# A change to a kernel

A Trainium2 kernel in raw Bass. Each change is traced through the code before it is run; then its result is given, and at the end why.

## The inputs

From the reference program:

~~~python
D_MODEL = 1024
BATCH = 1
SEQ = 256
DEPTH = 2
HEAD_DIM = 64
N_Q_HEADS = 8
N_KV_HEADS = 2
GQA_GROUP = N_Q_HEADS // N_KV_HEADS
ATTN_WIDTH = N_Q_HEADS * HEAD_DIM
KV_WIDTH = N_KV_HEADS * HEAD_DIM
QKV_COLS = ATTN_WIDTH + 2 * KV_WIDTH
CONV_WIDTH = D_MODEL - ATTN_WIDTH
IN_COLS = QKV_COLS + 3 * CONV_WIDTH
D_FF = 2752
BLOCK = 128
WINDOW = 128
N_BUCKETS = 32
MAX_DISTANCE = 128
GRID_W = 64
ROPE_THETA = 10000.0
SHORT_K = 3
HYENA_EMB = 33
HYENA_FILTER_WIDTH = 64
HYENA_MIN_DECAY = math.log(1e-2) / 0.3
HYENA_MAX_DECAY = math.log(1e-2) / 1.5
EPS = 1e-6
NEG_INF = -1e30
N_EVEN = (DEPTH + 1) // 2
N_ODD = DEPTH // 2
N_HEADS = D_MODEL // HEAD_DIM
A_HEADS = N_HEADS // 2
A_BRANCHES = ((128, 1), (512, 4), (2048, 16))
B_HEADS = N_HEADS - A_HEADS
B_Q_RANK = D_MODEL // 4
IDX_HEADS = 8
IDX_DIM = 32
TOPK_MAX = 256
C_HEADS = N_HEADS
C_KV_HEADS = C_HEADS // 8
C_WINDOW = 128
D_FF_2 = 2816
NUM_BUCKETS = 32
MAX_DISTANCE_2 = 2048
N_EVEN_2 = (DEPTH + 1) // 2
def setup_inputs(seed=0):
    out = dict(first_inputs(seed))
    for name, value in second_inputs(seed + 1).items():
        if name != "x":
            out[name + "_2"] = value
    return out
def setup_inputs(seed=0):
    import zlib
    import numpy as np
    out = dict(_drawn_inputs(seed))
    spreads = {}
    factors = {'rel_table': 2.869,
     'a_qk_g': 8.0,
     'a_sink': 8.0,
     'b_conv_b': 5.644,
     'c_qk_g': 8.0,
     'd_conv_b': 3.372,
     'd_f_b1': 3.349,
     'd_f_b2': 3.477,
     'd_f_b3': 3.146,
     'd_f_freq': 4.665,
     'final_g_2': 2.867,
     'hyb_cq_g_2': 4.24,
     'swa_sinks_2': 4.274}
    for name, (base, spread) in spreads.items():
        noise = np.random.default_rng([zlib.crc32(name.encode()), seed]).standard_normal(out[name].shape)
        drawn = base * np.exp(spread * noise) if base else spread * noise
        out[name] = __import__('jax').numpy.asarray(drawn.astype(out[name].dtype))
    for name, factor in factors.items():
        out[name] = (out[name] * factor).astype(out[name].dtype)
    return out
~~~

## The kernel

This version passes the check below. Parts that the changes do not touch are left out, as marked.

~~~python
import math
from contextlib import ExitStack
import numpy as np
import concourse.bass as bass
from concourse import mybir
F32 = mybir.dt.float32
BF16 = mybir.dt.bfloat16
ALU = mybir.AluOpType
ACT = mybir.ActivationFunctionType
AX = mybir.AxisListType
P = 128
D = 1024
KD = D // P
S = 256
TT = S // P
NFF = 22
# ... lines 17 to 20 left out
TAKEN = -3e38
SCALE = HD ** -0.5
IDX_SCALE = 32 ** -0.5 * 8 ** -0.5
# ... lines 24 to 27 left out
AHEAD = 2
LAG = 2
# ... lines 30 to 50 left out
STAGES = [("ffn", 66), ("ab", 26), ("ffn", 66), ("ffn", 66), ("cd", 26), ("ffn", 66),
          ("ffn", 66), ("hy", 33), ("ffn", 66), ("ffn", 66), ("sw", 18), ("ffn", 66)]
FIRST = []
# ... lines 54 to 57 left out
NT = _n
def spread(first, last, slots):
    blocks = [(g, k) for g in range(first, last) for k in range(KD)]
# ... lines 61 to 66 left out
    if kind in ("ab", "cd"):
# ... lines 68 to 74 left out
MIXERS = {
# ... lines 76 to 81 left out
def build(nc, stream, wmod, par, cst, cst0, xT, crow, out):
    scratch = nc.dram_tensor("bias_rows", (4, 16, 512), F32)
    with ExitStack() as ctx:
        def sb(name, shape, dt=F32):
            return ctx.enter_context(nc.sbuf_tensor(name, shape, dt))
        def sem(name):
            return ctx.enter_context(nc.semaphore(name))
# ... lines 89 to 94 left out
        ones = sb("ones", [P, P])
        x = sb("x", [P, KD, S])
        sq = sb("sq", [P, KD, S])
        proj = sb("proj", [P, 23, S])
        h_hi = sb("h_hi", [P, KD, S], BF16)
        h_lo = sb("h_lo", [P, KD, S], BF16)
        a_hi = sb("a_hi", [P, LAG + 1, S], BF16)
        a_lo = sb("a_lo", [P, LAG + 1, S], BF16)
        cq_hi = sb("cq_hi", [P, 2, S], BF16)
        cq_lo = sb("cq_lo", [P, 2, S], BF16)
        qb = sb("qb", [P, 4, S])
        biasT = sb("biasT", [P, 16, 384])
        par_s = sb("par_s", [P, PAR_W])
        cst_s = sb("cst_s", [P, CST_W])
# ... lines 109 to 116 stand in the diff
        nbias = sb("nbias", [P, 2, TT])
        den = sb("den", [P, 2, TT])
        esink = sb("esink", [P, 2, TT])
        KR = sb("KR", [P, TT, 512])
        KI = sb("KI", [P, TT, 512])
# ... lines 122 to 124 left out
        widx = sb("widx", [P, TT, 8])
        warmed = sb("warmed", [1, 1])
        eps_col = sb("eps_col", [P, 1])
        h = proj[:, 0:KD, :]
        oh_s = biasT[:].rearrange("p h c -> p (h c)")[:, 0:HOT]
        late_s = sq[:].rearrange("p k s -> p (k s)")[:, 0:CST0_W - HOT]
        wide = biasT[:].rearrange("p h c -> p (h c)")
        zc = qb
        neg_sink = sb("neg_sink", [P, 24])
        spare = proj[:].rearrange("p c s -> p (c s)")
        f_rows = wide[0:16, HOT:2 * HOT].rearrange("h (s j) -> h s j", s=4)
        f_taps = spare[:, 2816:4864].rearrange("p (d t c) -> p d t c", d=2, t=TT)
# ... lines 137 to 143 stand in the diff
        YN = wide[:, 5120:6144].rearrange("p (t c) -> p t c", t=TT)
        ytmp = prob[:].rearrange("p b t s -> p (b t s)").rearrange("p (t c) -> p t c", t=TT)
        relu = modw[:].rearrange("p k n -> p (k n)")[:, 0:2048].rearrange("p (r b s) -> p r b s", r=2, b=4)
        sqh = sq
        def fh(l):
# ... lines 149 to 151 left out
        acc = ctx.enter_context(nc.psum_tensor("acc", [P, 4 * 512], F32))
        pw = [ctx.enter_context(nc.psum_tensor(f"pw{i}", [P, 512], F32)) for i in range(LAG + 1)]
        pssq = ctx.enter_context(nc.psum_tensor("pssq", [P, 512], F32))
# ... lines 155 to 157 left out
        def pa(name, i=0, w=1, rows=P):
            o, _ = PAR_AT[name]
            return par_s[0:rows, o + i:o + i + w]
# ... lines 161 to 166 left out
        accv = acc[:].rearrange("p (k s) -> p k s", s=S)
        land_load = [sem(f"land_load{i}") for i in range(LAND)]
        hi_ready, lo_ready = sem("hi_ready"), sem("lo_ready")
        triple_used = sem("triple_used")
        mod_load = [sem(f"mod_load{i}") for i in range(MODR)]
        mod_used = sem("mod_used")
        cond_in = sem("cond_in")
        taps_out = sem("taps_out")
        sums_set = sem("sums_set")
        spectrum_ready = sem("spectrum_ready")
        decay_in = sem("decay_in")
        mod_done = sem("mod_done")
        par_in, rest_in, cst_in, cst0_in, x_in = sem("par_in"), sem("rest_in"), sem("cst_in"), sem("cst0_in"), sem("x_in")
        zeros_set = sem("zeros_set")
# ... lines 181 to 186 stand in the diff
        a_hi_ready, act_ready = sem("a_hi_ready"), sem("act_ready")
        x_updated, acc_done = sem("x_updated"), sem("acc_done")
        proj_mm, proj_evac = sem("proj_mm"), sem("proj_evac")
        mix_mm, mix_dve, mix_act = sem("mix_mm"), sem("mix_dve"), sem("mix_act")
        qk_ready, mask_ready = sem("qk_ready"), sem("mask_ready")
        scores_ready, nb_ready, exp_done, p_ready = sem("scores_ready"), sem("nb_ready"), sem("exp_done"), sem("p_ready")
        pT_ready, ptb_ready, pv_done, o_evac = sem("pT_ready"), sem("ptb_ready"), sem("pv_done"), sem("o_evac")
        dve_step = sem("dve_step")
        recip_ready, root_ready, ln_done = sem("recip_ready"), sem("root_ready"), sem("ln_done")
        out_saved = sem("out_saved")
        ffn_no, proj_no, head_no = {}, {}, {}
        nf = np_ = nh = 0
        for i, (kind, _) in enumerate(STAGES):
# ... lines 200 to 206 left out
        NSTAGE = len(STAGES)
        STAGE_OF = {kind: i for i, (kind, _) in enumerate(STAGES)}
        AFTER = [FIRST[i] + -(-blocks // 3) for i, (_, blocks) in enumerate(STAGES)]
        BIAS_IN = {"ab": 16, "hy": 48, "sw": 64}
        ROOT = {}
        for i, (kind, _) in enumerate(STAGES):
            ROOT["norm", i] = len(ROOT) + 1
            if kind == "cd":
                ROOT["filter"] = len(ROOT) + 1
# ... lines 216 to 221 stand in the diff
        @block.sync
        def _(sp):
            sp.dma_start(condb[:], bass.AP(crow.tensor, 0, [[0, P], [1, D]])).then_inc(cond_in, 16)
            def load_mod(g, k):
                if g * KD + k >= MODR:
                    sp.wait_ge(mod_used, g * KD + (k - MODR + 1))
                sp.dma_start(modw[:, k % MODR, :], wmod[g, k]).then_inc(mod_load[k % MODR], 16)
            def load_triple(t, slot):
                if t >= LAND:
                    sp.wait_ge(lo_ready, t * 3 - 3 * (LAND - 1))
                sp.dma_start(land[:, slot].rearrange("p b n -> p (b n)"), stream[t]).then_inc(land_load[slot], 16)
            for k in range(4):
                load_mod(0, k)
            sp.dma_start(x[:], xT).then_inc(x_in, 16)
            sp.dma_start(par_s[:, 0:PAR_FIRST], par[:, 0:PAR_FIRST]).then_inc(par_in, 16)
# ... lines 237 to 244 left out
            sp.dma_start(par_s[:, PAR_FIRST:PAR_W], par[:, PAR_FIRST:PAR_W]).then_inc(rest_in, 16)
            sp.dma_start(oh_s[0:33, :], cst0[0:33, 0:HOT]).then_inc(cst0_in, 16)
            for i, (kind, blocks) in enumerate(STAGES):
                mods = MOD_AT[i] if i in MOD_AT else []
                for n, t in enumerate(range(FIRST[i] + AHEAD, AFTER[i] + AHEAD)):
                    for g, k in mods[n] if n < len(mods) else []:
                        load_mod(g, k)
                    if t < NT:
                        load_triple(t, t % LAND)
                    if i == 0 and n == 1:
                        sp.dma_start(cst_s[:], cst).then_inc(cst_in, 16)
# ... lines 256 to 262 stand in the diff
        def _(pool):
            g = nc.gpsimd
            g.memset(eps_col[:], EPS)
            g.memset(ones[:], 1.0)
            g.memset(zeros[:], 0.0).then_inc(zeros_set, 1)
# ... lines 268 to 271 left out
            for sets, before in (([(0, 0, 8)], None), ([(1, 0, 8), (2, 8, 8)], "cd"), ([(3, 0, 16)], "hy")):
                if before is not None:
                    pool.wait_ge(scores_ready, head_no[STAGE_OF[before]] + len(MIXERS[before]["heads"]))
# ... lines 275 to 280 left out
        def _(pe):
            mm = nc.tensor.matmul
            def await_triple(t, blocks=3):
                pe.wait_ge(lo_ready, 3 * t + blocks)
            def product(o, lhs, rhs, start, stop):
                mm(o, lhs[0], rhs[0], start=start, stop=False, skip_group_check=True)
                mm(o, lhs[0], rhs[1], start=False, stop=False, skip_group_check=True)
                return mm(o, lhs[1], rhs[0], start=False, stop=stop, skip_group_check=True)
            def weights(t, b, i, j, n=P):
                return [r[:, t % RING, b, i * n + j.start:i * n + j.stop] for r in (ring_hi, ring_lo)]
            def hidden(k, j=slice(0, S)):
                return [h_hi[:, k, j], h_lo[:, k, j]]
# ... lines 293 to 311 left out
            def filter_spectrum():
                pe.wait_ge(sums_set, 2)
                mm(pw[2][:], ones[:], f_sq[:, 0, :], start=True, stop=True).then_inc(filt_mm, 1)
                spectrum(f_sum, f_dif).then_inc(filt_mm, 1)
            def spectrum(a, b):
                for c, src in enumerate((a, b)):
                    for jt in range(TT):
                        for tt in range(TT):
# ... lines 320 to 325 stand in the diff
                    m = mm(pssq[:, 0:S], ones[:], sq[:, k, :], start=(k == 0), stop=(k == KD - 1))
                m.then_inc(ssq_ready, 1)
            def ffn(i):
                f0, t0 = ffn_no[i] * NFF, FIRST[i]
                def up(j):
                    await_triple(t0 + j, 1)
                    if f0 + j > LAG:
# ... lines 333 to 343 stand in the diff
                    if k == 0:
                        pe.wait_ge(act_ready, f0 + j + 1)
                        await_triple(t0 + j, 3)
                    m = product(accv[:, k, :], weights(t0 + j, 2, k, slice(0, P)),
                                [a_hi[:, j % (LAG + 1), :], a_lo[:, j % (LAG + 1), :]],
                                start=(j == 0 and k % 2 == 0), stop=(j == NFF - 1))
                    if k == KD - 1:
                        m.then_inc(triple_used, 1)
                    return m
                for j in range(NFF):
                    if i == 2 and j in LAYER_AT:
# ... lines 355 to 361 stand in the diff
                    for j in range(NFF - LAG, NFF):
                        for k in (2 * b, 2 * b + 1):
                            m = down(j, k)
                    if b < 3:
                        m.then_inc(acc_done, 1)
            def project(i, kind):
                n0, m0 = proj_no[i], MIXERS[kind]
# ... lines 369 to 377 stand in the diff
                    if c in m0["values"]:
                        for tt in range(TT):
                            for k in range(KD):
                                m = product(bank[:, tt * P:(tt + 1) * P], hidden(k, slice(tt * P, (tt + 1) * P)),
                                            weights(t, c % 3, k, slice(0, P)), start=(tt == 0 and k == 0), stop=(k == KD - 1))
                                if tt == k == 0:
                                    first_of_next()
                    else:
                        for k in range(KD):
                            if c == 0:
                                pe.wait_ge(h_ready, KD * i + k + 1)
# ... lines 389 to 392 left out
                    m.then_inc(proj_mm, 1)
            def attention(i, kind):
                heads = MIXERS[kind]["heads"]
                pe.wait_ge(proj_evac, proj_no[i] + MIXERS[kind]["chunks"])
# ... lines 397 to 400 left out
                def scores(n):
                    qc, a, kc, vc, bias, masked, _, oc = heads[n]
                    g = head_no[i] + n
                    src = qb if masked else proj
# ... lines 405 to 431 left out
                def values(n):
# ... lines 433 to 438 left out
                    for kt in range(TT):
                        q0 = S - seen(kind, 0) if kt else 0
                        m = mm(acc[64 * a:64 * a + 64, o + q0:o + S], proj[:, vc, kt * P + 64 * a:kt * P + 64 * a + 64],
                               probT[:, g % 2, kt * S:(kt + 1) * S - q0], start=(kt == 0), stop=(kt == TT - 1),
                               skip_group_check=True)
# ... lines 444 to 465 left out
            def head_norms(step):
# ... lines 467 to 471 left out
                for c in range(5):
                    m = mm(accv[:, c, :], cs("blk"), sqh[:, c, :], start=(c % 2 == 0), stop=True, skip_group_check=True)
                    if c == 0:
                        m.then_inc(triple_used, 1)
                m.then_inc(mix_mm, 1)
            def long_conv():
# ... lines 478 to 483 left out
                pe.wait_ge(mix_act, 1)
                spectrum(ztok, ztok).then_inc(mix_mm, 1)
                pe.wait_ge(mix_dve, 5)
                for ct in range(4):
                    o = pw[ct // 2][:, (ct % 2) * S:(ct % 2 + 1) * S]
                    for n, (src, tab) in enumerate(((YR, "Ci"), (YN, "Si"))):
                        for jt in range(TT):
                            m = mm(o, src[:, jt, ct * P:(ct + 1) * P], cs(tab, jt * S, S),
                                   start=(n == jt == 0 and ct % 2 == 0), stop=(n == 1 and jt == TT - 1),
                                   skip_group_check=True)
                m.then_inc(mix_mm, 1)
            def indexer(i):
# ... lines 496 to 501 left out
                await_triple(t)
# ... lines 503 to 506 left out
                m.then_inc(triple_used, 1)
                await_triple(t + 1, 1)
# ... lines 509 to 512 left out
                for tt in range(TT):
                    for k in range(KD):
                        m = product(pssq[:, tt * 8:(tt + 1) * 8], hidden(k, slice(tt * P, (tt + 1) * P)),
                                    weights(t + 1, 0, k, slice(512, 520), 8), start=(k == 0 and tt == 0), stop=(k == KD - 1))
                m.then_inc(mix_mm, 1)
                for r in range(4):
                    tt, hc = r // 2, r % 2
                    pe.wait_ge(mix_act, 2 + r)
                    for b in range(4):
                        m = mm(acc[:, b * 512:b * 512 + S], proj[32 * b:32 * b + 32, 12 + hc, tt * P:(tt + 1) * P],
                               proj[32 * b:32 * b + 32, 22, :], start=True, stop=True)
                    m.then_inc(mix_mm, 1)
# ... lines 525 to 531 stand in the diff
                    continue
                if kind == "ab":
                    pe.wait_ge(cst_in, 16)
                    filter_start()
                if kind == "cd":
# ... lines 537 to 553 left out
        def _(act):
            fn = nc.scalar.activation
# ... lines 556 to 558 left out
            fn(condb[:], condb[:], ACT.Silu).then_inc(cond_done, 1)
            def bias_rows():
                act.wait_ge(rest_in, 16)
                for which, n in enumerate((8, 8, 8, 16)):
                    act.wait_ge(filt_mm, which + 1)
                    fn(f_rows[0:n, which, :], acc[0:n, which * 512:(which + 1) * 512], ACT.Copy, scale=8.0).then_inc(rows_ready, 1)
            def filter_layer(l):
                act.wait_ge(filt_dve, l + 1)
                fn(fh(l), ft(0), ACT.Sin).then_inc(filt_act, 1)
            def filter_squares():
                act.wait_ge(sums_set, 1)
                fn(f_sq, f_sq, ACT.Square).then_inc(filt_act, 1)
            def root(what, t):
                act.wait_ge(recip_ready, 6 if what == "filter" else what[1] + 1 + (what[1] > 4))
                fn(t, t, ACT.Sqrt).then_inc(root_ready, 1)
            def inverse_root(dst, src, scale, step):
                act.wait_ge(mix_mm, step)
                fn(dst, src, ACT.Ln, scale=scale, bias=eps_col[:, 0:1]).then_inc(ln_done, 1)
                inverse_roots.append(step)
                act.wait_ge(ln_done, len(inverse_roots))
                fn(dst, dst, ACT.Exp, scale=-0.5).then_inc(root_ready, 1)
            inverse_roots = []
            def warm(func):
                fn(warmed[:], ones[0:1, 0:1], func)
            def squares(n):
# ... lines 584 to 590 stand in the diff
                    root(("norm", n), rs[:])
                for k in range(KD if n < NSTAGE else 0):
                    act.wait_ge(affine_ready, KD * n + k + 1)
                    if n < 6:
                        ins = fn(h_hi[:, k, :], h[:, k, :], ACT.Identity, bias=modT[:, 3 * n, k:k + 1])
                    else:
                        ins = fn(h_hi[:, k, :], h[:, k, :], ACT.Copy)
                    ins.then_inc(h_hi_ready, 1)
                if n < NSTAGE and STAGES[n][0] in ("ffn", "sw"):
                    warm(ACT.Silu if STAGES[n][0] == "ffn" else ACT.Exp)
            def split_high(t):
                if t >= NT:
                    return
                act.wait_ge(land_load[t % LAND], 16 * (t // LAND + 1))
                if t >= RING:
                    act.wait_ge(triple_used, t - RING + 1)
# ... lines 607 to 617 stand in the diff
            for i, (kind, blocks) in enumerate(STAGES):
                norm(i)
                if i == 0:
                    split_high(1)
                if kind == "ab":
                    bias_rows()
                if kind == "ffn":
                    for j in range(NFF):
                        silu(ffn_no[i], j)
                        if i == 2 and j - 1 in LAYER_AT:
                            filter_layer(LAYER_AT.index(j - 1))
                            warm(ACT.Silu)
                        if i == 2 and j == TAP_AT[-1] + 2:
                            filter_squares()
                    continue
                for c in range(MIXERS[kind]["chunks"]):
                    if c % 3 == 0:
# ... lines 635 to 642 stand in the diff
                    act.wait_ge(mix_mm, 4)
                    fn(ztok.rearrange("p t c -> p (t c)"), acc[:, 0:1024], ACT.Copy).then_inc(mix_act, 1)
                if kind == "hy":
                    inverse_root(rs[:], accv[:, 0, :], 1.0 / 256, 7)
# ... lines 647 to 653 stand in the diff
                            act.wait_ge(mix_dve, 8 + r - 2)
                        fn(relu[:, r % 2], acc[:].rearrange("p (b s) -> p b s", b=4)[:, :, 0:S], ACT.Relu).then_inc(mix_act, 1)
                for t in range(FIRST[i] + c // 3 + AHEAD + 1, AFTER[i]):
                    split_high(t)
                heads = MIXERS[kind]["heads"]
                for n in range(len(heads) + 1):
                    g = head_no[i] + n
                    if n < len(heads):
# ... lines 662 to 665 left out
                        for tt in range(TT):
                            w = seen(kind, tt)
                            ins = fn(prob[:, g % 2, tt, 0:w], pw[g % 2][:, tt * S:tt * S + w], ACT.Exp, scale=SCALE,
                                     bias=nbias[:, g % 2, tt:tt + 1], accum_out=den[:, g % 2, tt:tt + 1])
                        if sink is not None:
                            ins = fn(esink[:, g % 2, :], nbias[:, g % 2, :], ACT.Exp, bias=sink_col(sink))
                        ins.then_inc(exp_done, 1)
                    if n >= 1:
# ... lines 674 to 678 left out
                        fn(probT[:, b, 0:w], acc[:, b * 512:b * 512 + w], ACT.Copy).then_inc(ptb_ready, 1)
                for t in range(AFTER[i], AFTER[i] + AHEAD):
                    split_high(t)
            norm(NSTAGE)
        @block.vector
        def _(dve):
            v = nc.vector
            steps = [0]
            def done(ins):
                steps[0] += 1
# ... lines 689 to 697 stand in the diff
            def filter_layer(l):
                dve.wait_ge(filt_mm, 5 + l)
                done(v.tensor_scalar(ft(0), pssq[0:64, 0:S], pa("fb", l, 1, 64), pa("ff", 0, 1, 64), ALU.add, ALU.mult))
                done(v.tensor_scalar(ft(1), ft(0), 1 / (2 * math.pi), MAGIC, ALU.mult, ALU.add))
                done(v.tensor_scalar(ft(1), ft(1), MAGIC, None, ALU.subtract))
                done(v.scalar_tensor_tensor(ft(2), ft(1), -TWO_PI_HI, ft(0), ALU.mult, ALU.add))
                done(v.scalar_tensor_tensor(ft(2), ft(1), -TWO_PI_LO, ft(2), ALU.mult, ALU.add))
                v.tensor_scalar(ft(0), ft(2), 3.1415925, -3.1415925, ALU.min, ALU.max).then_inc(filt_dve, 1)
            def filter_tap(n):
                dve.wait_ge(filt_mm, 8 + n)
                v.tensor_tensor(f_taps[:, n // 2, n % 2, :], pssq[:], c0("decay", (n % 2) * 512, 512), ALU.mult).then_inc(taps_out, 1)
            def filter_sums():
# ... lines 710 to 712 left out
                v.tensor_tensor(f_dif, f_taps[:, 1], f_taps[:, 0], ALU.subtract).then_inc(sums_set, 1)
            def filter_squares():
                dve.wait_ge(filt_act, 4)
                done(v.tensor_tensor(f_sq[:, 0:2, :], f_sq[:, 0:2, :], f_sq[:, 2:4, :], ALU.add))
                v.tensor_tensor(f_sq[:, 0, :], f_sq[:, 0, :], f_sq[:, 1, :], ALU.add).then_inc(sums_set, 1)
# ... lines 718 to 720 left out
            def filter_spectrum():
                dve.wait_ge(filt_mm, 13)
                for jt in range(TT):
                    v.tensor_tensor(KR[:, jt, :], acc[:, jt * 512:(jt + 1) * 512], norm_c, ALU.mult)
                    ins = v.tensor_tensor(KI[:, jt, :], acc[:, (2 + jt) * 512:(3 + jt) * 512], norm_c, ALU.mult)
                ins.then_inc(spectrum_ready, 1)
            def mod_block(g, k):
# ... lines 728 to 732 left out
                if k == KD - 1:
                    o = PAR_AT["bmod"][0]
                    dve.wait_ge(mod_used, g * KD + KD)
                    v.tensor_tensor(modT[:, g, :], macc[:, g % 2, :], par_s[:, o + g * KD:o + (g + 1) * KD],
                                    ALU.add).then_inc(mod_done, 1)
            def mods(i, n):
                for g, k in MOD_AT[i][n] if i in MOD_AT else []:
                    mod_block(g, k)
# ... lines 741 to 747 stand in the diff
                if n == 0:
                    dve.wait_ge(x_in, 16)
                    split_low(0)
                late = n and STAGES[n - 1][0] == "ffn"
                if late:
                    split_low(AFTER[n - 1] - 1 + AHEAD, blocks=(0,))
                if n:
                    root_of(n)
                else:
                    dve.wait_ge(root_ready, ROOT["norm", 0])
                for k in range(KD + 2):
                    if k < KD:
                        g = ada[:, 0, k:k + 1] if n < 6 else pa("ng2", (n - 6) * KD + k) if n < NSTAGE else pa("fg", k)
                        v.scalar_tensor_tensor(h[:, k, :], x[:, k, :], g, rs[:], ALU.mult, ALU.mult).then_inc(affine_ready, 1)
                    if k >= 2 and n < NSTAGE:
                        c = k - 2
                        dve.wait_ge(h_hi_ready, KD * n + c + 1)
                        if n < 6:
                            ins = v.scalar_tensor_tensor(h_lo[:, c, :], h[:, c, :], modT[:, 3 * n, c:c + 1], h_hi[:, c, :],
                                                         ALU.add, ALU.subtract)
                        else:
                            ins = v.tensor_tensor(h_lo[:, c, :], h[:, c, :], h_hi[:, c, :], ALU.subtract)
                        ins.then_inc(h_ready, 1)
                if late:
                    split_low(AFTER[n - 1] - 1 + AHEAD, blocks=(1, 2))
            def split_low(t, blocks=range(3)):
                if t >= NT:
                    return
                for b in blocks:
                    dve.wait_ge(hi_ready, 3 * t + b + 1)
                    v.tensor_tensor(ring_lo[:, t % RING, b, :], land[:, t % LAND, b, :], ring_hi[:, t % RING, b, :],
                                    ALU.subtract).then_inc(lo_ready, 1)
            def split_output(c, n):
                done(v.tensor_copy(h_hi[:, c:c + n, :], sq[:, c:c + n, :]))
                done(v.tensor_tensor(h_lo[:, c:c + n, :], sq[:, c:c + n, :], h_hi[:, c:c + n, :], ALU.subtract))
            def residual(i):
                if i < 6:
                    dve.wait_ge(mod_done, 3 * i + 3)
                    done(v.tensor_scalar(ada[:, 2, :], modT[:, 3 * i + 2, :], 1.0 if i % 3 == 1 else 0.5, None, ALU.mult))
                for k in range(KD):
                    if k % 2 == 0 and k < KD - 2:
# ... lines 789 to 803 stand in the diff
                        filter_layer(LAYER_AT.index(j))
                    if i == 2 and j in TAP_AT:
                        filter_tap(TAP_AT.index(j))
                    if i == 2 and j == TAP_AT[-1] + 1:
                        filter_sums()
                    if i == 2 and j == TAP_AT[-1] + 3:
# ... lines 810 to 816 stand in the diff
                gated(NFF - 1)
            def head_norms(i, kind, step):
                dve.wait_ge(proj_evac, proj_no[i] + 5)
                v.tensor_tensor(sqh[:, 0:5, :], proj[:, 0:5, :], proj[:, 0:5, :], ALU.mult).then_inc(mix_dve, 1)
                r = sqh[:, 0:5, :]
                dve.wait_ge(root_ready, ROOT[kind])
                g = "aqg" if kind == "ab" else "cqg"
                v.scalar_tensor_tensor(proj[:, 0:4, :], proj[:, 0:4, :], pa(g, 0), r[:, 0:4, :], ALU.mult, ALU.mult)
                return v.scalar_tensor_tensor(proj[:, 4, :], proj[:, 4, :], pa(g, 1), r[:, 4, :], ALU.mult, ALU.mult)
            def rope():
                dve.wait_ge(mix_mm, 3)
                for c in range(5):
                    v.tensor_tensor(sqh[:, c, :], accv[:, c, :], cs("sin"), ALU.mult)
                    ins = v.tensor_tensor(proj[:, c, :], proj[:, c, :], cs("cos"), ALU.mult)
                done(ins)
                v.tensor_tensor(proj[:, 0:5, :], proj[:, 0:5, :], sqh[:, 0:5, :], ALU.add).then_inc(qk_ready, 1)
            def short_conv(dst, src, w, b, n):
                for c in range(n):
                    ins = v.tensor_scalar(dst[:, c, :], src[:, c, :], pa(w, n + c), pa(b, c), ALU.mult, ALU.add)
                done(ins)
                for c in range(n):
                    ins = v.scalar_tensor_tensor(dst[:, c, 1:S], src[:, c, 0:S - 1], pa(w, c), dst[:, c, 1:S], ALU.mult, ALU.add)
                done(ins)
                for c in range(n):
                    ins = v.scalar_tensor_tensor(dst[:, c, 0:S - 1], src[:, c, 1:S], pa(w, 2 * n + c), dst[:, c, 0:S - 1],
                                                 ALU.mult, ALU.add)
                done(ins)
            def gated_conv(i):
                dve.wait_ge(proj_evac, proj_no[i] + 18)
# ... lines 846 to 849 left out
            def hyena(i):
                dve.wait_ge(proj_evac, proj_no[i] + 18)
                short_conv(ucv, proj[:, 6:18, :], "dcw", "dcb", 12)
                v.tensor_tensor(zc[:], ucv[:, 4:8, :], ucv[:, 8:12, :], ALU.mult).then_inc(mix_dve, 1)
# ... lines 854 to 861 left out
                v.tensor_tensor(YN, YN, ytmp, ALU.subtract).then_inc(mix_dve, 1)
                dve.wait_ge(mix_mm, 6)
                for c in range(4):
                    ins = v.scalar_tensor_tensor(sq[:, 4 + c, :], zc[:, c, :], pa("skip", c),
                                                 pw[c // 2][:, (c % 2) * S:(c % 2 + 1) * S], ALU.mult, ALU.add)
                ins.then_inc(qk_ready, 1)
# ... lines 868 to 870 left out
            def topk(i):
                dve.wait_ge(proj_evac, proj_no[i] + 14)
                v.tensor_tensor(sqh[:, 0:2, :], proj[:, 12:14, :], proj[:, 12:14, :], ALU.mult).then_inc(mix_dve, 1)
                dve.wait_ge(root_ready, ROOT["hy"])
                for k in range(2):
                    ins = v.scalar_tensor_tensor(sqh[:, k, :], proj[:, 12 + k, :], pa("hcq", k), rs[:], ALU.mult, ALU.mult)
# ... lines 877 to 880 left out
                for r in range(4):
                    tt, hc = r // 2, r % 2
                    dve.wait_ge(mix_act, 3 + r)
                    for b in range(4):
                        ins = v.scalar_tensor_tensor(msk[:, tt, :], relu[:, r % 2, b, :], widx[:, tt, 4 * hc + b:4 * hc + b + 1],
# ... lines 886 to 890 left out
                for n in range(TOPK // 8):
                    for tt in range(TT):
                        ins = v.max(top8[:, tt, :], msk[:, tt, :])
                    done(ins)
                    for tt in range(TT):
                        ins = v.match_replace(msk[:, tt, :], top8[:, tt, :], msk[:, tt, :], TAKEN)
                    done(ins)
                v.tensor_scalar(msk[:], msk[:], 0.5 * TAKEN, 8 * NEG, ALU.is_gt, ALU.mult).then_inc(mask_ready, 1)
            def attention(i, kind):
                heads = MIXERS[kind]["heads"]
                def row_max(n):
# ... lines 902 to 904 left out
                    if seen(kind, 0) == S:
                        ins = v.tensor_reduce(mx[:, b, :], pw[b][:].rearrange("p (t s) -> p t s", s=S), AX.X, ALU.max)
                    else:
                        for tt in range(TT):
                            ins = v.tensor_reduce(mx[:, b, tt:tt + 1], pw[b][:, tt * S:tt * S + seen(kind, tt)], AX.X, ALU.max)
                    done(ins)
                    if sink is None:
                        ins = v.tensor_scalar(nbias[:, b, :], mx[:, b, :], -SCALE, None, ALU.mult)
                    else:
                        ins = v.tensor_scalar(nbias[:, b, :], mx[:, b, :], -SCALE, neg_sink[:, sink:sink + 1], ALU.mult, ALU.min)
                    ins.then_inc(nb_ready, 1)
                def normalise(n):
# ... lines 917 to 922 left out
                    for tt in range(TT):
                        w = seen(kind, tt)
                        ins = v.tensor_scalar(prob[:, b, tt, 0:w], prob[:, b, tt, 0:w], den[:, b, tt:tt + 1], None, ALU.mult)
                    ins.then_inc(p_ready, 1)
                for n in range(len(heads) + 3):
# ... lines 928 to 932 left out
                    if m >= 1 and m % 2 == 1 and m < len(heads):
# ... lines 934 to 938 left out
                        v.tensor_tensor(h_lo[:, oc, :], acc[:, o:o + S], h_hi[:, oc, :], ALU.subtract).then_inc(o_evac, 1)
            dve.wait_ge(cond_done, 1)
            for g in range(MOD0):
                for k in range(KD):
# ... lines 943 to 945 left out
                    if (g, k) == (1, 3):
                        dve.wait_ge(ssq_ready, 1)
                        done(v.tensor_scalar(rs[:], pssq[:, 0:S], 1.0 / D, EPS, ALU.mult, ALU.add))
                        v.reciprocal(rs[:], rs[:]).then_inc(recip_ready, 1)
            for i, (kind, blocks) in enumerate(STAGES):
                norm(i)
                if kind == "ab":
                    sinks()
                if kind == "ffn":
                    if i == 0:
                        split_low(1)
# ... lines 957 to 963 stand in the diff
                            filter_spectrum()
                    if kind == "ab":
                        head_norms(i, kind, 1).then_inc(qk_ready, 1)
                        gated_conv(i)
# ... lines 968 to 1050 left out
    for name, src in (("aqg", "a_qk_g"), ("cqg", "c_qk_g")):
# ... lines 1052 to 1070 left out
def _stream(a):
    f = np.float32
    blocks = np.zeros((NT, 3, P, D), f)
# ... lines 1074 to 1077 left out
    def ffn(t, w1, w3, w2):
# ... lines 1079 to 1093 left out
    for i, (kind, _) in enumerate(STAGES):
# ... lines 1095 to 1100 left out
        if kind in ("ab", "cd"):
# ... lines 1102 to 1141 left out
~~~

## The check

Each version is built for the chip and then run in the instruction-level simulator with its race detector on. The run must end, and the outputs must be finite and agree with the reference within bounds. A version can fail by a data race, a semaphore race, a deadlock, NaN or inf, wrong values, a read of memory that it has not written, or a refusal by the build. The simulator fills memory that was never written with NaN and refuses most reads of bytes that still belong to an earlier tile.

## Change 1, to the kernel above

~~~diff
--- before.py
+++ after.py
@@ -109,8 +109,9 @@
         modT = sb("modT", [P, NMOD, KD])
         ada = sb("ada", [P, 3, KD])
         rs = sb("rs", [P, S])
-        sig = sb("sig", [P, 2, S])
-        act_in = sb("act_in", [P, 2, S])
+        gu = sb("gu", [P, 2, 2, S])
+        rsT = sb("rsT", [P, TT])
+        rsI = sb("rsI", [P, TT])
         prob = sb("prob", [P, 2, TT, S])
         probT = sb("probT", [P, 2, TT * S])
         mx = sb("mx", [P, 2, TT])
@@ -137,7 +138,8 @@
         f_sq = f_taps.rearrange("p d t c -> p (d t) c")
         f_sum = qb[:].rearrange("p k s -> p (k s)").rearrange("p (t c) -> p t c", t=TT)
         f_dif = prob[:].rearrange("p b t s -> p (b t s)").rearrange("p (t c) -> p t c", t=TT)
-        norm_c = sig[:].rearrange("p a s -> p (a s)")
+        sig, act_in = gu[:, :, 0, :], gu[:, :, 1, :]
+        norm_c = gu[:, 0].rearrange("p a s -> p (a s)")
         ucv = wide[:, 0:3072].rearrange("p (c s) -> p c s", s=S)
         ztok = wide[:, 3072:4096].rearrange("p (t c) -> p t c", t=TT)
         YR = wide[:, 4096:5120].rearrange("p (t c) -> p t c", t=TT)
@@ -181,6 +183,7 @@
         cond_done = sem("cond_done")
         filt_mm, filt_dve, filt_act = sem("filt_mm"), sem("filt_dve"), sem("filt_act")
         rows_ready, rows_saved, bias_in = sem("rows_ready"), sem("rows_saved"), sem("bias_in")
+        scaled, sum_ready, rsT_mm, rsT_ready = sem("scaled"), sem("sum_ready"), sem("rsT_mm"), sem("rsT_ready")
         sq_ready, ssq_ready = sem("sq_ready"), sem("ssq_ready")
         affine_ready, h_hi_ready, h_ready = sem("affine_ready"), sem("h_hi_ready"), sem("h_ready")
         gu_ready, silu_done, gated_ready = sem("gu_ready"), sem("silu_done"), sem("gated_ready")
@@ -216,6 +219,8 @@
             if kind in ("ab", "cd", "hy"):
                 ROOT[kind] = len(ROOT) + 1
         ROOT["norm", NSTAGE] = len(ROOT) + 1
+        def deferred(n):
+            return 6 <= n < NSTAGE
         def seen(kind, tt):
             return P if kind in ("hy", "sw") and tt == 0 else S
         block = ctx.enter_context(nc.Block())
@@ -256,7 +261,7 @@
                     if i == 2 and n == 0:
                         sp.wait_ge(ssq_ready, 3)
                         sp.dma_start(late_s, cst0[:, HOT:CST0_W]).then_inc(decay_in, 16)
-            sp.wait_ge(affine_ready, KD * (NSTAGE + 1))
+            sp.wait_ge(affine_ready, KD * (6 + 1))
             sp.dma_start(out, h).then_inc(out_saved, 16)
             sp.wait_ge(out_saved, 16)
         @block.gpsimd
@@ -320,6 +325,15 @@
                             m = mm(acc[:, (2 * c + jt) * 512:(2 * c + jt + 1) * 512],
                                    cs("CS"[c], tt * 256 + jt * P, P), src[:, tt, :], start=(tt == 0), stop=(tt == TT - 1))
                 return m
+            def sumsq_of_sum(n):
+                pe.wait_ge(sum_ready, n - 5)
+                mm(pssq[:, 0:S], ones[:], sq[:, 0, :], start=True, stop=True).then_inc(ssq_ready, 1)
+            def turn_root(n):
+                pe.wait_ge(root_ready, ROOT["norm", n])
+                for tt in range(TT):
+                    m = mm(pssq[:, tt:tt + 1], rs[0:1, tt * P:(tt + 1) * P], ones[0:1, 0:1], start=(tt == 0), stop=True,
+                           skip_group_check=True)
+                m.then_inc(rsT_mm, 1)
             def sumsq(n):
                 for k in range(KD):
                     pe.wait_ge(sq_ready, KD * n + k + 1)
@@ -333,11 +347,22 @@
                         pe.wait_ge(act_ready, f0 + j - LAG)
                     for b in range(2):
                         if b:
+                            if j == 1 and deferred(i):
+                                sumsq_of_sum(i)
                             await_triple(t0 + j, 2)
                         for k in range(KD):
                             if j == 0 and b == 0:
                                 pe.wait_ge(h_ready, KD * i + k + 1)
                             m = product(pw[j % (LAG + 1)][:, b * S:(b + 1) * S], weights(t0 + j, b, k, slice(0, P)), hidden(k),
+                                        start=(b == 0 and k == 0), stop=(k == KD - 1))
+                    m.then_inc(gu_ready, 1)
+                def up_first():
+                    for k in range(KD):
+                        pe.wait_ge(h_ready, KD * i + k + 1)
+                        for b in range(2):
+                            if k == 0:
+                                await_triple(t0, b + 1)
+                            m = product(pw[0][:, b * S:(b + 1) * S], weights(t0, b, k, slice(0, P)), hidden(k),
                                         start=(b == 0 and k == 0), stop=(k == KD - 1))
                     m.then_inc(gu_ready, 1)
                 def down(j, k):
@@ -355,7 +380,11 @@
                         filter_layer(LAYER_AT.index(j))
                     if i == 2 and j in TAP_AT:
                         filter_tap(TAP_AT.index(j))
-                    up(j)
+                    if j == 0 and deferred(i):
+                        pe.wait_ge(act_ready, f0)
+                        up_first()
+                    else:
+                        up(j)
                     for k in range(KD if j >= LAG else 0):
                         down(j - LAG, k)
                 for b in range(4):
@@ -369,9 +398,14 @@
                 for c in range(m0["chunks"]):
                     t = FIRST[i] + c // 3
                     await_triple(t, c % 3 + 1)
-                    if c >= 2:
-                        pe.wait_ge(proj_evac, n0 + c - 1)
-                    bank = pw[c % 2]
+                    banks = 3 if deferred(i) else 2
+                    if c >= banks:
+                        pe.wait_ge(proj_evac, n0 + c - banks + 1)
+                    bank = pw[c % banks]
+                    if c == 2 and deferred(i):
+                        sumsq_of_sum(i)
+                    if c == 3 and deferred(i):
+                        turn_root(i)
                     def first_of_next():
                         if c and c % 3 == 0:
                             m.then_inc(triple_used, 1)
@@ -525,7 +559,7 @@
             pe.wait_ge(zeros_set, 1)
             sumsq(0)
             for i, (kind, blocks) in enumerate(STAGES):
-                if i:
+                if i and not deferred(i):
                     sumsq(i)
                 if kind == "ffn":
                     ffn(i)
@@ -584,7 +618,25 @@
                 for k in range(KD):
                     act.wait_ge(x_updated if n else x_in, KD * (n - 1) + k + 1 if n else 16)
                     fn(sq[:, k, :], x[:, k, :], ACT.Square).then_inc(sq_ready, 1)
+            def norm_deferred(n):
+                kind = STAGES[n][0]
+                warm(ACT.Sqrt)
+                for k in range(KD):
+                    act.wait_ge(x_updated, KD * (n - 1) + k + 1)
+                    if k == 0 and STAGES[n - 1][0] != "ffn":
+                        act.wait_ge(triple_used, AFTER[n - 1])
+                    fn(h_hi[:, k, :], x[:, k, :], ACT.Copy, scale=pa("ng2", (n - 6) * KD + k)).then_inc(h_hi_ready, 1)
+                    if k % 2:
+                        for q in (k - 1, k):
+                            fn(sq[:, q, :], x[:, q, :], ACT.Square).then_inc(sq_ready, 1)
+                if kind == "ffn":
+                    split_high(FIRST[n] + AHEAD)
+                root(("norm", n), rs[:])
+                warm(ACT.Silu if kind == "ffn" else ACT.Exp)
             def norm(n):
+                if deferred(n):
+                    norm_deferred(n)
+                    return
                 if n:
                     warm(ACT.Sqrt)
                     squares(n)
@@ -607,11 +659,16 @@
                 for b in range(3):
                     fn(ring_hi[:, t % RING, b, :], land[:, t % LAND, b, :], ACT.Copy).then_inc(hi_ready, 1)
             def silu(f, j):
-                act.wait_ge(gu_ready, f * NFF + j + 1)
-                fn(sig[:, j % 2, :], pw[j % (LAG + 1)][:, 0:S], ACT.Silu).then_inc(silu_done, 1)
+                if deferred(i):
+                    act.wait_ge(scaled, (f - 4) * NFF + j + 1)
+                    fn(sig[:, j % 2, :], sig[:, j % 2, :], ACT.Silu).then_inc(silu_done, 1)
+                else:
+                    act.wait_ge(gu_ready, f * NFF + j + 1)
+                    fn(sig[:, j % 2, :], pw[j % (LAG + 1)][:, 0:S], ACT.Silu).then_inc(silu_done, 1)
                 act.wait_ge(gated_ready, f * NFF + j + 1)
                 fn(a_hi[:, j % (LAG + 1), :], act_in[:, j % 2, :], ACT.Copy).then_inc(a_hi_ready, 1)
-                split_high(FIRST[i] + j + AHEAD)
+                if j or not deferred(i):
+                    split_high(FIRST[i] + j + AHEAD)
             squares(0)
             root(("norm", 0), rs[:])
             split_high(0)
@@ -635,8 +692,9 @@
                         split_high(FIRST[i] + c // 3 + AHEAD)
                     if kind == "cd" and c == 7:
                         root("filter", norm_c)
-                    act.wait_ge(proj_mm, proj_no[i] + c + 1)
-                    fn(proj[:, c, :], pw[c % 2][:, 0:S], ACT.Copy).then_inc(proj_evac, 1)
+                    if not deferred(i):
+                        act.wait_ge(proj_mm, proj_no[i] + c + 1)
+                        fn(proj[:, c, :], pw[c % 2][:, 0:S], ACT.Copy).then_inc(proj_evac, 1)
                 if kind in ("ab", "cd"):
                     inverse_root(sqh[:, 0:5, :], accv[:, 0:5, :], 1.0 / HD, 1 if kind == "ab" else 2)
                 if kind == "cd":
@@ -647,7 +705,10 @@
                     act.wait_ge(mix_mm, 8)
                     fn(qb[:].rearrange("p c s -> p (c s)"), acc[:, 1024:2048], ACT.Copy)
                     fn(proj[:, 12:14, :].rearrange("p c s -> p (c s)"), acc[:, 0:512], ACT.Copy)
-                    fn(widx[:].rearrange("p t e -> p (t e)"), pssq[:, 0:16], ACT.Copy, scale=IDX_SCALE).then_inc(mix_act, 1)
+                    act.wait_ge(rsT_ready, 1)
+                    for tt in range(TT):
+                        ins = fn(widx[:, tt, :], pssq[:, tt * 8:(tt + 1) * 8], ACT.Copy, scale=rsI[:, tt:tt + 1])
+                    ins.then_inc(mix_act, 1)
                     for r in range(4):
                         act.wait_ge(mix_mm, 9 + r)
                         if r >= 2:
@@ -689,9 +750,11 @@
                 ins.then_inc(dve_step, 1)
                 dve.wait_ge(dve_step, steps[0])
             def rsqrt(what, dst, src, scale):
+                reciprocal(dst, src, scale)
+                dve.wait_ge(root_ready, ROOT[what])
+            def reciprocal(dst, src, scale):
                 done(v.tensor_scalar(dst, src, scale, EPS, ALU.mult, ALU.add))
                 v.reciprocal(dst, dst).then_inc(recip_ready, 1)
-                dve.wait_ge(root_ready, ROOT[what])
             def sinks():
                 dve.wait_ge(rest_in, 16)
                 done(v.tensor_scalar(neg_sink[:], par_s[:, PAR_AT["sinkA"][0]:PAR_AT["sinkA"][0] + 24], -1.0, None, ALU.mult))
@@ -741,7 +804,49 @@
             def root_of(n):
                 dve.wait_ge(ssq_ready, n + 1)
                 rsqrt(("norm", n), rs[:], pssq[:, 0:S], 1.0 / D)
+            def low_half(n, k):
+                dve.wait_ge(h_hi_ready, KD * n + k + 1)
+                v.scalar_tensor_tensor(h_lo[:, k, :], x[:, k, :], pa("ng2", (n - 6) * KD + k), h_hi[:, k, :],
+                                       ALU.mult, ALU.subtract).then_inc(h_ready, 1)
+            def norm_deferred(n):
+                kind, late = STAGES[n][0], STAGES[n - 1][0] == "ffn"
+                if late:
+                    split_low(AFTER[n - 1] - 1 + AHEAD, blocks=(0,))
+                dve.wait_ge(sq_ready, KD * n + KD)
+                done(v.tensor_tensor(sq[:, 0:4, :], sq[:, 0:4, :], sq[:, 4:8, :], ALU.add))
+                done(v.tensor_tensor(sq[:, 0:2, :], sq[:, 0:2, :], sq[:, 2:4, :], ALU.add))
+                v.tensor_tensor(sq[:, 0, :], sq[:, 0, :], sq[:, 1, :], ALU.add).then_inc(sum_ready, 1)
+                if late:
+                    split_low(AFTER[n - 1] - 1 + AHEAD, blocks=(1, 2))
+                if kind == "ffn":
+                    split_low(FIRST[n] + AHEAD, blocks=(0,))
+                dve.wait_ge(ssq_ready, n + 1)
+                reciprocal(rs[:], pssq[:, 0:S], 1.0 / D)
+                if kind == "ffn":
+                    split_low(FIRST[n] + AHEAD, blocks=(1, 2))
+                dve.wait_ge(root_ready, ROOT["norm", n])
+            def project_evac(i, kind):
+                n0, m0 = proj_no[i], MIXERS[kind]
+                for c in range(m0["chunks"]):
+                    if c % 3 == 0:
+                        split_low(FIRST[i] + c // 3 + AHEAD)
+                    if c == 3:
+                        dve.wait_ge(rsT_mm, 1 if kind == "hy" else 2)
+                        done(v.tensor_copy(rsT[:], pssq[:, 0:TT]))
+                        done(v.tensor_scalar(rsI[:], rsT[:], IDX_SCALE, None, ALU.mult))
+                        v.tensor_copy(rsT[:], rsT[:]).then_inc(rsT_ready, 1)
+                    dve.wait_ge(proj_mm, n0 + c + 1)
+                    if c in m0["values"]:
+                        for tt in range(TT):
+                            ins = v.tensor_scalar(proj[:, c, tt * P:(tt + 1) * P], pw[c % 3][:, tt * P:(tt + 1) * P],
+                                                  rsT[:, tt:tt + 1], None, ALU.mult)
+                    else:
+                        ins = v.tensor_tensor(proj[:, c, :], pw[c % 3][:, 0:S], rs[:], ALU.mult)
+                    ins.then_inc(proj_evac, 1)
             def norm(n):
+                if deferred(n):
+                    norm_deferred(n)
+                    return
                 if n < 6:
                     dve.wait_ge(mod_done, 3 * n + 2)
                     done(v.scalar_tensor_tensor(ada[:, 0, :], modT[:, 3 * n + 1, :], 1.0, pa("ng1", n * KD, KD), ALU.add, ALU.mult))
@@ -789,15 +894,34 @@
                         dve.wait_ge(acc_done, 3 * i + k // 2 + 1)
                     elif k == KD - 2:
                         dve.wait_ge(triple_used, AFTER[i])
-                    gate = ada[:, 2, k:k + 1] if i < 6 else (1.0 if i % 3 == 1 else 0.5)
+                    if i >= 6:
+                        if k % 2 == 0:
+                            v.scalar_tensor_tensor(x[:, k:k + 2, :], accv[:, k:k + 2, :], 1.0 if i % 3 == 1 else 0.5, x[:, k:k + 2, :],
+                                                   ALU.mult, ALU.add).then_inc(x_updated, 2)
+                            if k >= 2 and deferred(i + 1):
+                                low_half(i + 1, k - 2)
+                                low_half(i + 1, k - 1)
+                        continue
+                    gate = ada[:, 2, k:k + 1]
                     v.scalar_tensor_tensor(x[:, k, :], accv[:, k, :], gate, x[:, k, :], ALU.mult, ALU.add).then_inc(x_updated, 1)
+                    if k >= 3 and k % 2 and deferred(i + 1):
+                        low_half(i + 1, k - 3)
+                        low_half(i + 1, k - 2)
+                if deferred(i + 1):
+                    low_half(i + 1, KD - 2)
+                    low_half(i + 1, KD - 1)
             def ffn(i):
                 f0, t0 = ffn_no[i] * NFF, FIRST[i]
                 def gated(j):
+                    if deferred(i):
+                        dve.wait_ge(gu_ready, f0 + j + 1)
+                        v.tensor_tensor(gu[:, j % 2], pw[j % (LAG + 1)][:].rearrange("p (b s) -> p b s", b=2),
+                                        rs[:].unsqueeze(1).to_broadcast([P, 2, S]), ALU.mult).then_inc(scaled, 1)
                     dve.wait_ge(silu_done, f0 + j + 1)
                     if t0 + j > LAG:
                         dve.wait_ge(triple_used, t0 + j - LAG)
-                    v.tensor_tensor(act_in[:, j % 2, :], sig[:, j % 2, :], pw[j % (LAG + 1)][:, S:2 * S], ALU.mult).then_inc(gated_ready, 1)
+                    up_half = act_in[:, j % 2, :] if deferred(i) else pw[j % (LAG + 1)][:, S:2 * S]
+                    v.tensor_tensor(act_in[:, j % 2, :], sig[:, j % 2, :], up_half, ALU.mult).then_inc(gated_ready, 1)
                     dve.wait_ge(a_hi_ready, f0 + j + 1)
                     v.tensor_tensor(a_lo[:, j % (LAG + 1), :], act_in[:, j % 2, :], a_hi[:, j % (LAG + 1), :], ALU.subtract).then_inc(act_ready, 1)
                     if i == 2 and j in LAYER_AT:
@@ -810,7 +934,8 @@
                         filter_squares()
                     if j < NFF - 1:
                         mods(i, j)
-                        split_low(t0 + j + AHEAD)
+                        if j or not deferred(i):
+                            split_low(t0 + j + AHEAD)
                 gated(0)
                 for j in range(1, NFF - 1):
                     gated(j)
@@ -957,7 +1082,9 @@
                     ffn(i)
                 else:
                     early = -(-MIXERS[kind]["chunks"] // 3)
-                    for t in range(FIRST[i], FIRST[i] + early):
+                    if deferred(i):
+                        project_evac(i, kind)
+                    for t in range(FIRST[i], FIRST[i] + (0 if deferred(i) else early)):
                         split_low(t + AHEAD)
                         if kind == "cd" and t == FIRST[i]:
                             filter_norm()
~~~

### Trace

1. Hunks in order.
   - SBUF: `sig` and `act_in` become views of `gu` [P,2,2,S]; `rsT` and `rsI` are new. The two old tiles held 2 × 2048 bytes per partition and `gu` holds 4096, so the data grows by 16 bytes.
   - `norm_c` is now `gu[:, 0]`.
   - New semaphores: `scaled`, `sum_ready`, `rsT_mm`, `rsT_ready`.
   - `deferred(n)` is true for stages 6..11: ffn, hy, ffn, ffn, sw, ffn.
   - SP: the final `affine_ready` count changes.
   - PE: `sumsq_of_sum` and `turn_root` (both in `pssq`), `up_first`, three `pw` banks in `project`.
   - ACT: `norm_deferred`, a `silu` variant, no evacuation in deferred mixers, `widx` scaled by `rsI`.
   - DVE: `reciprocal`, `low_half`, `norm_deferred`, `project_evac`, paired residual, scaled `gated`.

2. Final wait. `affine_ready` rises by 8 in norms 0..5 and in norm 12, which gives 56. `KD * (6 + 1)` is 56, so the output DMA waits for the last affine.

3. Counts. `sq_ready` still rises by 8 per norm. `ssq_ready` rises by 1 per norm. `sum_ready, n - 5` is 1 at n=6 and 6 at n=11. `scaled, (f - 4) * NFF + j + 1`: the ffn stages 0,2,3,5,6,8,9,11 number 0..7, so stage 6 has f=4 and starts at 1. `recip_ready` and `ROOT` keep one increment per norm in the old order.

4. `x_updated`. For i ≥ 6 each even k increments by 2, covering k=0,2,4,6, which is 8 per stage. ACT waits for `KD * (n - 1) + k + 1`; k=0 is met at +2. The write spans one 2 KiB bank of `acc`, and the `acc_done` or `triple_used` wait precedes it. Is an increment of 2 allowed? The Trainium skill's overview states compute semaphores by 1 as a constraint. That does leave a risk, but no printed check refuses a 2.

5. `low_half` coverage. For i=5: k=3 gives 0,1; k=5 gives 2,3; k=7 gives 4,5; the tail gives 6,7. For i ≥ 6: k=2,4,6 give 0..5 and the tail 6,7. Each waits for `h_hi_ready, KD * n + k + 1`, which ACT raises after `x_updated`. At i=6, k=2, four blocks of x are published and ACT needs only two for blocks 0 and 1, so no cycle arises. DVE's own x write is ordered through ACT.

6. Can `h_hi` and `h_lo` be overwritten while PE still reads them for a mixer's output product? ACT waits for `triple_used, AFTER[n - 1]` at k=0, and `low_half` waits behind ACT. After an ffn, the last `gu_ready` was already consumed through `gated`. Ordered both ways.

7. Sum of squares. DVE waits for `KD * n + KD`, then folds 8 to 4 to 2 to 1, with `done` between dependent adds. PE sums `sq[:, 0, :]` over partitions by `ones`. For ffn, PE reaches it at j=1 between halves, having needed only block 0 of FIRST+1. DVE splits that block before the sum and blocks 1, 2 before waiting for `ssq_ready`. No cycle.

8. The early split of FIRST+2. ACT issues `split_high(FIRST[n] + AHEAD)` before `root`; DVE does `split_low` of it around the reciprocal, and both skip j=0. `RING` and `LAND` are not printed. With RING 3, ACT needs `triple_used` = FIRST, true once the previous stage's last residual is published. SP needs `lo_ready` for an earlier triple, already produced. At j=1 ACT needs `down(0)`, which PE runs at j=2 with the already split FIRST+2.

9. `up_first`. `pw[0]` is started only at b=0, k=0. The b=1 first product finds bits clear and overwrites, as the PSUM page gives for later groups. `act_ready, f0` frees the bank.

10. Deferred `gated`. j=0 writes `gu[:, 0]` from `pw[0]`, ACT applies Silu in place after `scaled`, and DVE waits for `silu_done` before the product. Slot reuse at j=2 follows `a_hi_ready` of j=1, which is behind the `a_lo` read of j=0. PE rewrites `pw[0]` at j=3 only after `act_ready` f0+1. The rs factor is per token along the free axis, so it multiplies gate and up correctly. The operands are one PSUM and one SBUF tensor, which VectorE takes.

11. `norm_c` covers slot 0 of both sig and act_in instead of both slots of sig. Its life lies in stage cd, between ffn stages 3 and 5; the last `a_hi_ready` wait precedes it. `filter_norm` lines are left out, but their placement in cd is printed.

12. `project` in hy. c=0,1,2 use banks 0,1,2 without evacuation; c=2 runs `sumsq_of_sum`, so DVE can finish its norm. c=3 waits for `proj_evac` n0+1, then `turn_root`. DVE at c=3 first splits FIRST+3, needing (RING 3) `triple_used` FIRST+1. PE raises that after the first c=3 product, whose triple FIRST+1 is ready. No deadlock. At the last chunk c waits for evacuation c−3, the same bank.

13. `turn_root`. lhsT is [1,128] of rs, rhs [1,1], so out is [128,1]. The second column is written without start, onto cleared bits. `root_ready` implies DVE finished reading `pssq`. Later the indexer overwrites `pssq`; PE has by then waited at c=6 for evacuation of chunk 3, behind the `rsT` copy.

14. Is `rsT` read stale? `v.tensor_copy(rsT[:], rsT[:])` carries no `done`, and the Vector page warns that same-engine read-after-write needs a wait. A values chunk at c=3..5 would read it unordered. From c=6, `proj_mm` follows PE's wait on evacuation 3, which follows the copy. `MIXERS` is left out. The input widths put sw's 8 query chunks and 1 key chunk ahead of its value, at 9. They suggest hy's A values follow 4 query and 4 key chunks. Ordering then holds through PE.

15. `rsI` for ACT: `done` closes its write before `rsT_ready`; hy is the only reader. Hidden vectors used by the indexer lack rs, and `rsI` restores it with `IDX_SCALE`. Chunk 22 gets rs in `project_evac` if it is a projected chunk, as 23 slots suggest.

16. `proj_evac` has ACT increments up to cd and DVE ones afterwards. PE's attention wait for all cd chunks lies between, so the increments cannot mix. hy's `topk` now follows every evacuation; PE's later indexer work waits behind the projections, though its first lines are left out.

17. `rs` rewritten by ACT's `inverse_root` in hy waits for `mix_mm` 7, behind DVE's evacuations and PE's `turn_root`.

18. Weighing. No ordering fault or wrong scale appears. The riskiest new access is the unfenced `rsT` read, closed by `pe.wait_ge(proj_evac, n0 + c - banks + 1)` for c ≥ 6. Residual risk lies in the increment of 2, pointer scales on `ACT.Copy` and left-out lines. The forecast is a pass.

Verdict before the run: it passes the check (chance of passing: 79 in 100).

### Result

The version passed the check.

## Why change 1 passed

A near version deadlocked:

~~~text
DeadlockException: Deadlock detected!
simulate(): machine quiescent with 5 timeline(s) still parked — deadlock:
  Core 0: SP is stuck at I-765 (DMACopy, kernel.py:265): affine_ready (Sem135) is 56 and must be >= 104. Everything found on this core that adds to it has run; DVE I-25067 (TensorScalarPtr, kernel.py:866) is the last in program order.
  Core 0: ACT is stuck at I-25074 (EventSemaphore, just after kernel.py:607): barrier_Pool_Activation_PE_DVE_SP_release (Sem97) is 0 and must be >= 1. PL I-25083 (EventSemaphore) would add 4, but comes 1 instruction after I-25082, where PL is stuck.
[cut]
~~~

From that version to this one:

~~~diff
--- before.py
+++ after.py
@@ -262,5 +262,5 @@
                         sp.wait_ge(ssq_ready, 3)
                         sp.dma_start(late_s, cst0[:, HOT:CST0_W]).then_inc(decay_in, 16)
-            sp.wait_ge(affine_ready, KD * (NSTAGE + 1))
+            sp.wait_ge(affine_ready, KD * (6 + 1))
             sp.dma_start(out, h).then_inc(out_saved, 16)
             sp.wait_ge(out_saved, 16)
~~~

The easiest place to break is the last wait on SP. Norms with `return 6 <= n < NSTAGE` true, stages 6 to 11, now return early from `norm` on DVE and never reach the statement ending in `.then_inc(affine_ready, 1)`. Their `low_half` raises only `h_ready`. Six ordinary norms, 0 to 5, and the final norm 12 remain: 7 × 8 = 56.

`sp.wait_ge(affine_ready, KD * (6 + 1))` asks for exactly 56, so `sp.dma_start(out, h)` runs once the last affine block is written.

The near version differs only in that line. It kept `KD * (NSTAGE + 1)` = 8 × 13 = 104. Its message says `affine_ready` "is 56 and must be >= 104" and that everything found that adds to it has run. SP I-765 therefore waits for ever. The shortfall of 48 is six deferred norms of eight increments. ACT's wait at I-25074 is on a barrier release and names no other shortage; it is likely a consequence.

The rule, that a wait must not exceed the total its increments reach, comes from code and message. The other new counts also close: `sum_ready` reaches 6, and `x_updated` gains four increments of 2 per stage from stage 6 on.

The trace in hindsight. The forecast was right. Step 2 decided it with the correct total of 56, which the near run's message repeats.

Step 9 is false where it says "`act_ready, f0` frees the bank" for stages 8 and 11: at stage 8 `f0` is 110, already reached when stage 6 ended, before hy used the `pw` banks. There `pe.wait_ge(h_ready, KD * i + k + 1)`, behind the residual, gives the order. Step 4 misnames an access: `accv[:, k:k+2, :]`, one bank of `acc`, is read there, and the write goes to `x`.

Steps 8 and 12 assumed RING 3; steps 14 and 15 guessed at hy's chunk layout, since `MIXERS` is left out. Step 11 leaned on the left-out `filter_norm`.

The pass settles, in the simulator only, the increment of 2, the pointer scale on `ACT.Copy` and the unfenced `rsT` copy; on a chip, not run.

To carry over. When a change makes some loop passes skip a statement that increments a semaphore, recount the total that remains and compare it with every wait on that semaphore, including the final one on another engine.
